# A change to a kernel

A Trainium2 kernel in Tile. Each change is traced through the code before it is run; then its result is given, and at the end why.

## The inputs

From the reference program:

~~~python
D_MODEL = 1024
BATCH = 1
SEQ = 512
DEPTH = 2
HEAD_DIM = 64
ATTN_Q_HEADS = D_MODEL // (2 * HEAD_DIM)
ATTN_KV_HEADS = max(1, ATTN_Q_HEADS // 4)
RET_HEADS = D_MODEL // (2 * HEAD_DIM)
ATTN_WIDTH = ATTN_Q_HEADS * HEAD_DIM
KV_WIDTH = ATTN_KV_HEADS * HEAD_DIM
RET_WIDTH = RET_HEADS * HEAD_DIM
MIX_WIDTH = ATTN_WIDTH + RET_WIDTH
IN_SPLITS = (ATTN_WIDTH,
             ATTN_WIDTH + KV_WIDTH,
             ATTN_WIDTH + 2 * KV_WIDTH,
             ATTN_WIDTH + 2 * KV_WIDTH + RET_WIDTH,
             ATTN_WIDTH + 2 * KV_WIDTH + 2 * RET_WIDTH,
             ATTN_WIDTH + 2 * KV_WIDTH + 3 * RET_WIDTH)
IN_WIDTH = ATTN_WIDTH + 2 * KV_WIDTH + 4 * RET_WIDTH
WINDOW = 128
ATTN_BLOCK = 128
RET_CHUNK = 128
ROPE_THETA = 10000.0
RET_THETA = 10000.0
D_FF = ((8 * D_MODEL // 3 + 127) // 128) * 128
LN_EPS = 1e-5
GN_EPS = 1e-6
DEEPNORM_ALPHA = (2 * DEPTH) ** 0.25
DEEPNORM_BETA = (8 * DEPTH) ** -0.25
_drawn_inputs = setup_inputs
def setup_inputs(seed: int = 0) -> dict:
    key = jax.random.key(seed)
    ks = jax.random.split(key, 16)
    f32 = jnp.float32
    x = jax.random.normal(ks[0], (BATCH, SEQ, D_MODEL), f32)
    col_scale = jnp.concatenate([
        jnp.ones((ATTN_WIDTH + KV_WIDTH,), f32),
        jnp.full((KV_WIDTH,), DEEPNORM_BETA, f32),
        jnp.ones((2 * RET_WIDTH,), f32),
        jnp.full((RET_WIDTH,), DEEPNORM_BETA, f32),
        jnp.ones((RET_WIDTH,), f32)])
    w_in = jax.random.normal(ks[1], (DEPTH, D_MODEL, IN_WIDTH), f32) * (D_MODEL ** -0.5) * col_scale
    w_out = jax.random.normal(ks[2], (DEPTH, MIX_WIDTH, D_MODEL), f32) * (MIX_WIDTH ** -0.5) * DEEPNORM_BETA
    attn_sinks = 0.5 * jax.random.normal(ks[3], (DEPTH, ATTN_Q_HEADS), f32)
    ffn1_w_gu = jax.random.normal(ks[4], (DEPTH, D_MODEL, 2 * D_FF), f32) * (D_MODEL ** -0.5) * DEEPNORM_BETA
    ffn1_w_down = jax.random.normal(ks[5], (DEPTH, D_FF, D_MODEL), f32) * (D_FF ** -0.5) * DEEPNORM_BETA
    ffn2_w_gu = jax.random.normal(ks[6], (DEPTH, D_MODEL, 2 * D_FF), f32) * (D_MODEL ** -0.5) * DEEPNORM_BETA
    ffn2_w_down = jax.random.normal(ks[7], (DEPTH, D_FF, D_MODEL), f32) * (D_FF ** -0.5) * DEEPNORM_BETA
    ln1_g = 1.0 + 0.02 * jax.random.normal(ks[8], (DEPTH, D_MODEL), f32)
    ln1_b = 0.02 * jax.random.normal(ks[9], (DEPTH, D_MODEL), f32)
    ln2_g = 1.0 + 0.02 * jax.random.normal(ks[10], (DEPTH, D_MODEL), f32)
    ln2_b = 0.02 * jax.random.normal(ks[11], (DEPTH, D_MODEL), f32)
    ln3_g = 1.0 + 0.02 * jax.random.normal(ks[12], (DEPTH, D_MODEL), f32)
    ln3_b = 0.02 * jax.random.normal(ks[13], (DEPTH, D_MODEL), f32)
    return {"x": x, "w_in": w_in, "w_out": w_out, "attn_sinks": attn_sinks,
            "ffn1_w_gu": ffn1_w_gu, "ffn1_w_down": ffn1_w_down,
            "ffn2_w_gu": ffn2_w_gu, "ffn2_w_down": ffn2_w_down,
            "ln1_g": ln1_g, "ln1_b": ln1_b, "ln2_g": ln2_g, "ln2_b": ln2_b,
            "ln3_g": ln3_g, "ln3_b": ln3_b}
def setup_inputs(seed=0):
    import zlib
    import numpy as np
    out = dict(_drawn_inputs(seed))
    spreads = {}
    factors = {}
    for name, (base, spread) in spreads.items():
        noise = np.random.default_rng([zlib.crc32(name.encode()), seed]).standard_normal(out[name].shape)
        drawn = base * np.exp(spread * noise) if base else spread * noise
        out[name] = __import__('jax').numpy.asarray(drawn.astype(out[name].dtype))
    for name, factor in factors.items():
        out[name] = (out[name] * factor).astype(out[name].dtype)
    return out
~~~

## The kernel

This version passes the check below.

~~~python
import math
from contextlib import ExitStack
import concourse.bass as bass
from concourse import mybir
from concourse.masks import make_identity
F32 = mybir.dt.float32
F32R = mybir.dt.float32r
AF = mybir.ActivationFunctionType
ALU = mybir.AluOpType
AX = mybir.AxisListType
PSUM = bass.MemoryType.PSUM
DEPTH = 2
SEQ = 512
D = 1024
DFF = 2816
P = 128
KC = D // P
NFP = DFF // 256
NF = DFF // P
NT = SEQ // P
HD = 64
ALPHA = (2 * DEPTH) ** 0.25
LN_EPS = 1e-5
GN_EPS = 1e-6
SCALE = HD ** -0.5
TAIL = 4
SEVEN = (2, 3, 4, 5, 6, 7, 8, 9, 10)
UBUFS = 6
LOOK = 6
DELAY = (4, 3, 9, 9)
QA, KA, VA, QR, KR, VR, GR = 0, 512, 640, 768, 1280, 1792, 2304
NOSYNC = mybir.DependencyInfo(mybir.DependencyClass.NoSync, mybir.DependencyReason.DATA)
class Weights:
    def __init__(self, T, items):
        self.T, self.items = T, items
        self.emitted = self.taken = self.out = 0
        self.ready = []
        self.raws, self.nraw = {}, 0
    def pump(self):
        while self.emitted < len(self.items) and self.emitted < self.taken + LOOK:
            raw, load, pool, cut = self.items[self.emitted]
            if pool is None and self.out >= UBUFS:
                return
            self.load(raw, load)
            if pool is None:
                self.out += 1
                hi, lo = self.T.units()
            else:
                hi, lo = pool()
            self.ready.append(cut(self.raws[raw], hi, lo))
            self.emitted += 1
            for r2, l2, _, _ in self.items[self.emitted :]:
                if r2 != raw:
                    self.load(r2, l2)
                    break
    def load(self, raw, fn):
        if raw not in self.raws:
            self.raws[raw] = fn()
    def take(self):
        self.out += 1
        return self.T.units()
    def get(self):
        self.pump()
        self.taken += 1
        return self.ready.pop(0)
    def done(self, n=1):
        self.out -= n
        self.pump()
class Trunk:
    def __init__(self, tc, ctx):
        self.tc, self.nc = tc, tc.nc
        self.n = 0
        self.now = 0
        self.tasks = []
        nc = self.nc
        self.base = ctx.enter_context(tc.tile_pool(name="base", bufs=1))
        self.rawp = ctx.enter_context(tc.tile_pool(name="rawp", bufs=2))
        self.unit = ctx.enter_context(tc.tile_pool(name="unit", bufs=UBUFS))
        self.small = ctx.enter_context(tc.tile_pool(name="small", bufs=4))
        self.psum = ctx.enter_context(tc.tile_pool(name="psum", bufs=8, space=PSUM))
        self.ident = self.base.tile([P, P], F32, name="ident")
        make_identity(nc, self.ident)
        self.mhalf = self.base.tile([P, 8], F32, name="mhalf")
        nc.vector.memset(self.mhalf, -0.5)
        self.xh = self.base.tile([P, KC, SEQ], F32R, name="xh")
        self.xl = self.base.tile([P, KC, SEQ], F32R, name="xl")
        self.Y = self.base.tile([P, NT, D], F32, name="Y")
    def spawn(self, gen, delay=0):
        task = [self.now + delay, gen]
        self.tasks.append(task)
        return task
    def run(self, task):
        w = next(task[1], None)
        if w is None:
            self.tasks.remove(task)
            return False
        task[0] = self.now + w
        return True
    def step(self):
        self.now += 1
        for task in list(self.tasks):
            while task in self.tasks and task[0] <= self.now:
                self.run(task)
    def finish(self, tasks):
        for task in tasks:
            while task in self.tasks:
                self.run(task)
    def nm(self, s):
        self.n += 1
        return f"{s}_{self.n}"
    def ps(self):
        return self.psum.tile([P, 512], F32, tag="ps", name=self.nm("ps"))
    def raw(self):
        return self.rawp.tile([P, 2048], F32, tag="raw", name=self.nm("raw"))
    def units(self, pool=None, tag="u", bufs=None):
        pool = pool or self.unit
        kw = {} if bufs is None else {"bufs": bufs}
        hi = pool.tile([P, 1024], F32R, tag=tag + "h", name=self.nm("uh"), **kw)
        lo = pool.tile([P, 1024], F32R, tag=tag + "l", name=self.nm("ul"), **kw)
        return hi, lo
    def split(self, hi, lo, src):
        self.nc.scalar.copy(hi, src)
        self.nc.vector.tensor_sub(lo, src, hi.bitcast(F32))
    def mm3(self, out, a, b, start, stop):
        (ah, al), (bh, bl) = a, b
        mm = self.nc.tensor.matmul
        mm(out, ah, bh, start=start, stop=False)
        mm(out, ah, bl, start=False, stop=False)
        mm(out, al, bh, start=False, stop=stop)
    def chain(self, ins, prev):
        if prev is not None:
            self.tc.add_manual_dep(ins.ins, prev.ins.name, NOSYNC, reason="bank order")
        return ins
    def cols_item(self, w, c0, key):
        def load():
            v = self.raw().rearrange("p (k c) -> p k c", k=KC)
            self.nc.sync.dma_start(v, w[:, c0 : c0 + 256].rearrange("(k p) c -> p k c", p=P))
            return v
        def cut(c):
            def go(v, hi, lo):
                hv, lv = (t.rearrange("p (k c) -> p k c", k=KC) for t in (hi, lo))
                self.split(hv, lv, v[:, :, c * P : (c + 1) * P])
                return hv, lv
            return go
        return [(key, load, None, cut(c)) for c in range(2)]
    def pair_item(self, w, c0, key):
        load = self.cols_item(w, c0, key)[0][1]
        def cut(c):
            def go(v, hi, lo):
                r = v[:, :, c * P : (c + 1) * P].rearrange("p k (h i e) -> p k h i e", h=2, e=2)
                h5, l5 = (t.rearrange("p (k h e i) -> p k h e i", k=KC, h=2, e=2) for t in (hi, lo))
                for e in range(2):
                    self.split(h5[:, :, :, e, :], l5[:, :, :, e, :], r[:, :, :, :, e])
                return [t.rearrange("p (k c) -> p k c", k=KC) for t in (hi, lo)]
            return go
        return [(key, load, None, cut(c)) for c in range(2)]
    def heads_item(self, w, cp, key):
        def load():
            v = self.raw().rearrange("p (k v e) -> p k v e", k=KC, v=2)
            for kv in range(2):
                c0 = QA + kv * 256 + cp * P
                self.nc.sync.dma_start(v[:, :, kv, :], w[:, c0 : c0 + P].rearrange("(k p) c -> p k c", p=P))
            return v
        def cut(c):
            def go(v, hi, lo):
                h4, l4 = (t.rearrange("p (k v e) -> p k v e", k=KC, v=2) for t in (hi, lo))
                self.split(h4, l4, v[:, :, :, c * HD : (c + 1) * HD])
                return [t.rearrange("p (k c) -> p k c", k=KC) for t in (hi, lo)]
            return go
        return [(key, load, None, cut(c)) for c in range(2)]
    def wide_item(self, w, c0, kh, key):
        def load():
            v = self.raw().rearrange("p (k c) -> p k c", k=4)
            self.nc.sync.dma_start(v, w[kh * 512 : (kh + 1) * 512, c0 : c0 + 512].rearrange("(k p) c -> p k c", p=P))
            return v
        def cut(j):
            def go(v, hi, lo):
                hv, lv = (t.rearrange("p (k c) -> p k c", k=2) for t in (hi, lo))
                self.split(hv, lv, v[:, 2 * j : 2 * j + 2, :])
                return hv, lv
            return go
        return [(key, load, None, cut(j)) for j in range(2)]
    def rows_item(self, w, r0, key, pools, heads=False):
        def load():
            v = self.raw().rearrange("p (c n) -> p c n", c=2)
            if heads:
                for kv in range(2):
                    q0 = kv * 256 + r0 // 2
                    self.nc.sync.dma_start(v[kv * HD : (kv + 1) * HD],
                                           w[q0 : q0 + P, :].rearrange("(c p) n -> p c n", p=HD))
            else:
                self.nc.sync.dma_start(v, w[r0 : r0 + 256, :].rearrange("(c p) n -> p c n", p=P))
            return v
        def cut(c):
            def go(v, hi, lo):
                self.split(hi, lo, v[:, c, :])
                return hi, lo
            return go
        return [(key, load, pools[c], cut(c)) for c in range(2)]
    def seven_items(self, a, u):
        sums = {}
        def blocks(v):
            h = KC // 2
            return v[:, :h, :P], v[:, h:, :P], v[:, :h, P:], v[:, h:, P:]
        def wide(t):
            return t.rearrange("p (k c) -> p k c", k=KC)
        def first(v, hi, lo):
            hv, lv = wide(hi), wide(lo)
            self.split(hv, lv, v[:, :, :P])
            return hv, lv
        def s12(q):
            def go(v, hi, lo):
                s = sums[q] = self.gpool.tile([P, 4, KC // 2, P], F32, tag="S", name=self.nm("S"), bufs=2)
                a11, a12, a21, a22 = blocks(v)
                self.nc.vector.tensor_add(s[:, 0], a21, a22)
                self.nc.vector.tensor_sub(s[:, 1], s[:, 0], a11)
                hv, lv = wide(hi), wide(lo)
                self.split(hv, lv, s[:, 0:2].rearrange("p s k c -> p (s k) c"))
                return hv, lv
            return go
        def s34(q):
            def go(v, hi, lo):
                s = sums[q]
                a11, a12, a21, a22 = blocks(v)
                self.nc.vector.tensor_sub(s[:, 2], a11, a21)
                self.nc.vector.tensor_sub(s[:, 3], a12, s[:, 1])
                hv, lv = wide(hi), wide(lo)
                self.split(hv, lv, s[:, 2:4].rearrange("p s k c -> p (s k) c"))
                return hv, lv
            return go
        def last(v, hi, lo):
            hv, lv = wide(hi), wide(lo)
            for i, r in enumerate((self.W.raws[a[0][0]], v)):
                ks = slice(i * (KC // 2), (i + 1) * (KC // 2))
                self.split(hv[:, ks], lv[:, ks], blocks(r)[3])
            return hv, lv
        (ka, la, _, _), (ku, lu, _, _) = a[0], u[0]
        return [(ka, la, None, first), (ka, la, None, s12(0)), (ka, la, None, s34(0)), (ku, lu, None, last),
                (ku, lu, None, first), (ku, lu, None, s12(1)), (ku, lu, None, s34(1))]
    def ffn_items(self, gu, down, key):
        items = []
        for fp in range(NFP):
            a = self.cols_item(gu, fp * 256, (key, "a", fp))
            u = self.cols_item(gu, DFF + fp * 256, (key, "u", fp))
            items += self.seven_items(a, u) if fp in SEVEN else a + u
        for fp in range(NFP):
            late = [self.tail_units if fp * 2 + c >= NF - TAIL else None for c in range(2)]
            items += self.rows_item(down, fp * 256, (key, "d", fp), late)
        return items
    def mix_items(self, w_in, w_out, key):
        items = self.cols_item(w_in, KA, (key, "kv"))
        for cp in range(2):
            items += self.heads_item(w_in, cp, (key, "q", cp))
        for kh in range(2):
            items += self.wide_item(w_in, VR, kh, (key, "vr", kh))
        for pp in range(2):
            k = self.pair_item(w_in, KR + pp * 256, (key, "kr", pp))
            q = self.pair_item(w_in, QR + pp * 256, (key, "qr", pp))
            items += k + q
        for kh in range(2):
            items += self.wide_item(w_in, GR, kh, (key, "gr", kh))
        for j in range(4):
            items += self.rows_item(w_out, j * 256, (key, "o", j), [self.out_units if j < 2 else None] * 2, j < 2)
        return items
    def proj(self, out, u, t0, t1):
        hv, lv = u
        for k in range(KC):
            self.mm3(out, (hv[:, k, :], lv[:, k, :]),
                     (self.xh[:, k, t0:t1], self.xl[:, k, t0:t1]), k == 0, k == KC - 1)
            if k == KC - 1 or (k == KC // 2 - 1 and t1 - t0 == SEQ):
                yield
    def projs(self, *args):
        for _ in self.proj(*args):
            self.step()
    def proj_tok(self, out, us, t):
        ts = slice(t * P, (t + 1) * P)
        for k in range(KC):
            hv, lv = us[k // 2]
            self.mm3(out, (self.xh[:, k, ts], self.xl[:, k, ts]), (hv[:, k % 2, :], lv[:, k % 2, :]),
                     k == 0, k == KC - 1)
            if k % 4 == 3:
                self.step()
    def to_xT(self, src, t, c0, dst=None):
        nc = self.nc
        xh, xl = dst or (self.xh, self.xl)
        b = self.ps()
        for c in range(4):
            nc.tensor.transpose(b[:, c * P : (c + 1) * P], src[:, c * P : (c + 1) * P], self.ident)
        bv = b.rearrange("p (c t) -> p c t", c=4)
        ts = slice(t * P, (t + 1) * P)
        self.split(xh[:, c0 : c0 + 4, ts], xl[:, c0 : c0 + 4, ts], bv)
    def y_to_xT(self, t):
        self.to_xT(self.Y[:, t, :512], t, 0)
        self.to_xT(self.Y[:, t, 512:], t, 4)
        yield 0
    def load_ln(self, pool, g, b, tag="ln"):
        gb = pool.tile([P, 2, D], F32, tag=tag, name=self.nm("ln"))
        self.nc.sync.dma_start(gb[:, 0, :], g.partition_broadcast(P))
        self.nc.sync.dma_start(gb[:, 1, :], b.partition_broadcast(P))
        return gb[:, 0, :], gb[:, 1, :]
    def norm(self, t, halves, gb, out=None, delay=4):
        nc = self.nc
        g, b = gb
        y = self.Y[:, t, :]
        st = self.small.tile([P, 2, 6], F32, tag="st", name=self.nm("st"))
        for h in range(2):
            hs = slice(h * 512, (h + 1) * 512)
            nc.vector.scalar_tensor_tensor(out=y[:, hs], in0=y[:, hs], scalar=ALPHA, in1=halves[h],
                                           op0=ALU.mult, op1=ALU.add)
            nc.vector.bn_stats(out=st[:, h, :], in_=y[:, hs])
        mv = self.small.tile([P, 2], F32, tag="mv", name=self.nm("mv"))
        nc.vector.bn_aggr(out=mv, in_=st)
        ve = self.small.tile([P, 1], F32, tag="ve", name=self.nm("ve"))
        nc.vector.tensor_scalar_add(ve, mv[:, 1:2], LN_EPS)
        rs = self.small.tile([P, 1], F32, tag="rs", name=self.nm("rs"))
        nc.gpsimd.tensor_tensor(out=rs, in0=ve, in1=self.mhalf[:, 0:1], op=ALU.pow)
        nc.vector.scalar_tensor_tensor(out=y, in0=y, scalar=mv[:, 0:1], in1=g, op0=ALU.subtract, op1=ALU.mult)
        parts = [slice(0, D)] if out is None else [slice(0, 512), slice(512, D)]
        for hs in parts:
            nc.vector.scalar_tensor_tensor(out=y[:, hs], in0=y[:, hs], scalar=rs, in1=b[:, hs],
                                           op0=ALU.mult, op1=ALU.add)
            if out is not None:
                nc.sync.dma_start(out[t * P : (t + 1) * P, hs], y[:, hs])
        if out is None:
            self.pend.append(self.spawn(self.y_to_xT(t), delay))
    def tail_units(self):
        return self.units(self.fpool, "tl", TAIL)
    def ffn(self, g, b, out=None):
        nc, tc, W = self.nc, self.tc, self.W
        with ExitStack() as ctx:
            hpool = ctx.enter_context(tc.tile_pool(name=self.nm("ffnh"), bufs=1))
            gctx = ExitStack()
            gp = self.gpool = gctx.enter_context(tc.tile_pool(name=self.nm("ffng"), bufs=1))
            hT = hpool.tile([P, NF, SEQ], F32, name=self.nm("hT"))
            H = KC // 2
            Th = gp.tile([P, 4, H, 256], F32R, name=self.nm("Th"))
            Tl = gp.tile([P, 4, H, 256], F32R, name=self.nm("Tl"))
            def sums_of_x():
                x = hT[:, NF - KC :, :]
                B = [[x[:, i * H : (i + 1) * H, j * 256 : (j + 1) * 256] for j in range(2)] for i in range(2)]
                for i in range(2):
                    ks = slice(i * H, (i + 1) * H)
                    for j in range(2):
                        ts = slice(j * 256, (j + 1) * 256)
                        nc.vector.tensor_add(B[i][j], self.xh[:, ks, ts].bitcast(F32), self.xl[:, ks, ts].bitcast(F32))
                        yield 1
                for i, (dst, p_, q_) in enumerate(((B[0][0], B[0][1], B[0][0]), (B[0][1], B[1][1], B[0][1]),
                                                   (B[1][1], B[1][1], B[0][0]), (B[1][0], B[1][0], B[1][1]))):
                    nc.vector.tensor_sub(dst, p_, q_)
                    self.split(Th[:, i], Tl[:, i], dst)
                    yield 1
            def product(out, u, ui, b):
                for k in range(H):
                    self.mm3(out, (u[0][:, ui * H + k, :], u[1][:, ui * H + k, :]),
                             (b[0][:, k, :], b[1][:, k, :]), k == 0, k == H - 1)
            def xb(i, j):
                return [v[:, i * H : (i + 1) * H, j * 256 : (j + 1) * 256] for v in (self.xh, self.xl)]
            def tb(i):
                return Th[:, i], Tl[:, i]
            T1, T3, T2, T4 = (tb(i) for i in range(4))
            def seven(u0, getu, q, u22):
                w, x, y, z = (self.ps() for _ in range(4))
                lo, hi = slice(0, 256), slice(256, 512)
                C = gp.tile([P, 5, 256], F32, tag="C", name=self.nm("C"), bufs=2)
                p1 = gp.tile([P, 256], F32, tag="p1", name=self.nm("p1"), bufs=2)
                t = gp.tile([P, 512], F32, tag="t2", name=self.nm("t2"), bufs=2)
                two = lambda v: v.rearrange("p (b c) -> p b c", b=2)
                product(w[:, lo], u0, 0, xb(0, 0))
                nc.scalar.copy(p1, w[:, lo])
                product(x[:, hi], u0, 1, xb(1, 0))
                W.done()
                self.step()
                us = getu()
                product(y[:, lo], us, 0, T1)
                product(x[:, lo], us, 1, T2)
                W.done()
                self.step()
                nc.vector.tensor_add(C[:, 0:2], p1[:, None, :].to_broadcast([P, 2, 256]), two(x))
                us = getu()
                product(y[:, hi], us, 0, T3)
                nc.vector.tensor_add(two(t), C[:, 0:1, :].to_broadcast([P, 2, 256]), two(y))
                product(z[:, lo], us, 1, xb(1, 1))
                W.done()
                self.step()
                nc.vector.tensor_add(C[:, 4], t[:, hi], y[:, lo])
                u22 = u22 or getu()
                product(z[:, hi], u22, q, T4)
                self.step()
                nc.vector.tensor_add(C[:, 2:4], two(t), two(z))
                return C[:, 1:5].rearrange("p b c -> p (b c)"), u22
            def glu7(fp):
                a, u22 = seven(W.get(), W.get, 0, None)
                nc.scalar.activation(a, a, AF.Silu)
                u, _ = seven(W.get(), W.get, 1, u22)
                W.done()
                nc.vector.scalar_tensor_tensor(out=hT[:, 2 * fp : 2 * fp + 2, :].rearrange("p f t -> p (f t)"), in0=u,
                                               scalar=0.5, in1=a, op0=ALU.mult, op1=ALU.mult)
            def gate(f, a, u, t0, t1):
                sa = gp.tile([P, 512], F32, tag="t2", name=self.nm("t2"), bufs=2)
                nc.scalar.activation(sa[:, : t1 - t0], a[:, : t1 - t0], AF.Silu)
                nc.vector.scalar_tensor_tensor(out=hT[:, f, t0:t1], in0=u[:, : t1 - t0], scalar=0.5,
                                               in1=sa[:, : t1 - t0], op0=ALU.mult, op1=ALU.mult)
            def glu(au, f, t0, t1):
                a, u = self.ps(), self.ps()
                self.projs(a[:, : t1 - t0], au[0], t0, t1)
                self.projs(u[:, : t1 - t0], au[1], t0, t1)
                gate(f, a, u, t0, t1)
            for fp in range(NFP):
                if fp == 0:
                    us = [W.get() for _ in range(6)]
                    au = [(us[0], us[2]), (us[1], us[3])]
                    self.finish(self.pend[:2])
                    more = []
                    for t0 in (0, 256):
                        for c in range(2):
                            glu(au[c], c, t0, t0 + 256)
                            if t0:
                                W.done(2)
                        self.finish(self.pend[2:])
                        if not t0:
                            xs = self.spawn(sums_of_x(), 1)
                        self.pend = []
                        more.append(self.ps())
                        self.projs(more[-1][:, :256], us[4], t0, t0 + 256)
                    W.done()
                    continue
                if fp == 1:
                    a1, u0 = us[5], W.get()
                    for i in range(2):
                        t0 = i * 256
                        u = self.ps()
                        self.projs(u[:, :256], u0, t0, t0 + 256)
                        gate(2, more[i], u, t0, t0 + 256)
                    W.done()
                    u1 = W.get()
                    glu((a1, u1), 3, 0, SEQ)
                    W.done(2)
                    continue
                if fp == NFP - 1:
                    early = W.take()
                    hv = [v.rearrange("p (f t) -> p f t", f=2) for v in early]
                    self.split(hv[0], hv[1], hT[:, 0:2, :])
                if fp in SEVEN:
                    self.finish([xs])
                    glu7(fp)
                    continue
                a0, a1, u0 = W.get(), W.get(), W.get()
                glu((a0, u0), fp * 2, 0, SEQ)
                W.done(2)
                u1 = W.get()
                glu((a1, u1), fp * 2 + 1, 0, SEQ)
                W.done(2)
            gctx.close()
            pool = self.fpool = ctx.enter_context(tc.tile_pool(name=self.nm("ffnd"), bufs=1))
            acc = [[self.ps() for _ in range(2)] for _ in range(NT)]
            def halves():
                for f in range(2):
                    yield hv[0][:, f, :], hv[1][:, f, :]
                for f in range(2, NF):
                    hh = pool.tile([P, 512], F32R, tag="hh", name=self.nm("hh"), bufs=TAIL)
                    hl = pool.tile([P, 512], F32R, tag="hl", name=self.nm("hl"), bufs=TAIL)
                    self.split(hh, hl, hT[:, f, :])
                    yield hh, hl
            def down(f, u, h, t, q):
                ts = slice(t * P, (t + 1) * P)
                hs = slice(q * 512, (q + 1) * 512)
                self.mm3(acc[t][q], (h[0][:, ts], h[1][:, ts]), (u[0][:, hs], u[1][:, hs]), f == 0, f == NF - 1)
            split = halves()
            ahead = [next(split), next(split)]
            for f in range(NF - TAIL):
                if f == NF // 3:
                    gb = self.load_ln(pool, g, b)
                u, h = W.get(), ahead.pop(0)
                ahead.append(next(split))
                for t in range(NT):
                    for q in range(2):
                        down(f, u, h, t, q)
                    if t % 2:
                        self.step()
                W.done(2 if f == 1 else 1)
            ahead += list(split)
            us = [W.get() for _ in range(TAIL)]
            self.pend = []
            for t in range(NT):
                for q in range(2):
                    for i in range(TAIL):
                        down(NF - TAIL + i, us[i], ahead[i], t, q)
                    self.step()
                self.norm(t, acc[t], gb, out, DELAY[t])
    def big(self, shape, dt=F32):
        return self.mpool.tile(shape, dt, tag="t4k", name=self.nm("b"), bufs=8)
    def out_units(self):
        return self.big([P, 1024], F32R), self.big([P, 1024], F32R)
    def tmp(self, tag, bufs, dt=F32):
        return self.cpool.tile([P, 512], dt, tag=tag, name=self.nm(tag), bufs=bufs)
    def mixer(self, sinks, cst, g, b):
        nc, tc, W = self.nc, self.tc, self.W
        with ExitStack() as ctx:
            cp = self.cpool = ctx.enter_context(tc.tile_pool(name=self.nm("mixc"), bufs=1))
            pool = self.mpool = ctx.enter_context(tc.tile_pool(name=self.nm("mix"), bufs=1))
            self.c = {}
            c = self.c
            def const(name, tag=None):
                ap = cst[name]
                c[name] = cp.tile(list(ap.shape), F32, tag=tag or name, name=self.nm(name))
                nc.sync.dma_start(c[name], ap)
            const("ropeC", "cos")
            const("ropeS", "sin")
            for name in ("band", "causal", "diag", "rsc"):
                const(name)
            sk = c["sk"] = cp.tile([P, 8], F32, name=self.nm("sk"))
            nc.sync.dma_start(sk, sinks.partition_broadcast(P))
            c["nsk"] = cp.tile([P, 8], F32, name=self.nm("nsk"))
            nc.vector.tensor_scalar_mul(c["nsk"], sk, -1.0)
            self.kT = [self.tmp("qk", 6, F32R) for _ in range(2)]
            vaT = self.tmp("rr", 7)
            va = self.va = [cp.tile([P, 2, NT, P], F32R, name=self.nm("va")) for _ in range(2)]
            self.qT = [[self.big([P, 2, SEQ], F32R) for _ in range(2)] for _ in range(2)]
            for v in va:
                for kv in range(2):
                    nc.gpsimd.memset(v[:, kv, :, (1 - kv) * HD : (2 - kv) * HD].bitcast(F32), 0.0)
            self.O = pool.tile([P, NT, 512], F32, name=self.nm("O"))
            yah = pool.tile([P, 4, SEQ], F32R, name=self.nm("yah"))
            yal = pool.tile([P, 4, SEQ], F32R, name=self.nm("yal"))
            self.ya = (yah, yal)
            vr = self.vr = pool.tile([P, NT, 512], F32, tag="vr", name=self.nm("vr"))
            def emit_T(kind, u, t0, t1):
                n = t1 - t0
                b_ = self.ps()
                self.projs(b_[:, :n], u, t0, t1)
                C, S = c["ropeC"][:, t0:t1], c["ropeS"][:, t0:t1]
                if kind == "v":
                    nc.scalar.copy(vaT[:, t0:t1], b_[:, :n])
                    return
                r_ = self.tmp("rr", 7)
                self.rotate(r_[:, :n], b_, C, S, n)
                if kind == "k":
                    hi, lo = (x[:, t0:t1] for x in self.kT)
                else:
                    hi, lo = (x[:, kind % 2, t0:t1] for x in self.qT[kind // 2])
                self.split(hi, lo, r_[:, :n])
            first = [(kind, W.get()) for kind in ("k", "v", 0, 1, 2)]
            self.finish(self.pend[:2])
            for kind, u in first:
                if kind in (1, 2):
                    self.finish([self.pend[1 + kind]])
                emit_T(kind, u, 0, 256)
            self.pend = []
            for kind, u in first:
                emit_T(kind, u, 256, SEQ)
                W.done()
            emit_T(3, W.get(), 0, SEQ)
            W.done()
            const("retC", "cos")
            const("retS", "sin")
            b_ = self.ps()
            for n in range(NT):
                nc.tensor.transpose(b_[:, n * P : (n + 1) * P], vaT[:, n * P : (n + 1) * P], self.ident)
            for kv in range(2):
                cs = slice(kv * HD, (kv + 1) * HD)
                self.split(va[0][:, kv, :, cs], va[1][:, kv, :, cs], b_.rearrange("p (n c) -> p n c", n=NT)[:, :, cs])
            att, ret = [], []
            us = [W.get() for _ in range(4)]
            for t in range(NT):
                acc = self.ps()
                self.proj_tok(acc, us, t)
                if t == 0:
                    for n in range(NT):
                        rec = {}
                        for kv in range(2):
                            att.append(self.spawn(self.attention(n, kv, rec), 2 * (2 * n + kv)))
                nc.scalar.copy(vr[:, t, :], acc)
            W.done(4)
            for pp in range(2):
                kq = [[None, None], [None, None]]
                for i in range(2):
                    for cc in range(2):
                        b_ = self.ps()
                        self.projs(b_, W.get(), 0, SEQ)
                        W.done()
                        dst = self.tmp("qk", 6)
                        self.rotate(dst, b_, c["retC"], c["retS"], SEQ)
                        kq[cc][i] = dst
                        if i:
                            ret.append(self.spawn(self.retention(pp * 2 + cc, kq[cc][1], kq[cc][0]), 2))
            us = [W.get() for _ in range(4)]
            gates = []
            for t in range(NT):
                acc = self.ps()
                self.proj_tok(acc, us, t)
                sg = self.tmp("rr", 7)
                nc.scalar.activation(sg, acc, AF.Silu)
                gates.append(sg)
                if t == 2:
                    self.finish(att)
                    self.finish(ret)
                    gb = self.load_ln(pool, g, b, "vr")
            W.done(4)
            def gated(t):
                nc.vector.tensor_mul(gates[t], gates[t], self.O[:, t, :])
                yield 0
                self.to_xT(gates[t], t, 0)
            gd = [self.spawn(gated(0), 0)]
            self.finish(gd)
            gd = [None] + [self.spawn(gated(t), 4 * (t - 1) + 1) for t in range(1, NT)]
            wo = [W.get() for _ in range(8)]
            self.pend = []
            for t in range(NT):
                acc = [self.ps() for _ in range(2)]
                ts = slice(t * P, (t + 1) * P)
                for j in range(8):
                    if j == 4 and t:
                        self.finish([gd[t]])
                    yh, yl = self.ya if j < 4 else (self.xh, self.xl)
                    cc = j % 4
                    for h in range(2):
                        hs = slice(h * 512, (h + 1) * 512)
                        self.mm3(acc[h], (yh[:, cc, ts], yl[:, cc, ts]), (wo[j][0][:, hs], wo[j][1][:, hs]),
                                 j == 0, j == 7)
                    if j % 2:
                        self.step()
                self.norm(t, acc, gb)
            W.done(4)
    def rotate(self, dst, src, C, S, n):
        nc = self.nc
        sw = self.tmp("sw", 2)
        for q in range(4):
            o = q ^ 1
            nc.scalar.copy(sw[q * 32 : q * 32 + 32, :n], src[o * 32 : o * 32 + 32, :n])
        nc.vector.tensor_mul(dst, src[:, :n], C)
        nc.gpsimd.tensor_mul(sw[:, :n], sw[:, :n], S)
        nc.vector.tensor_add(dst, dst, sw[:, :n])
    def attention(self, n, kv, rec):
        nc = self.nc
        c = self.c
        k0 = max(n - 1, 0) * P
        nk = (n + 1) * P - k0
        nb = nk // P
        ns = slice(n * P, (n + 1) * P)
        pr = slice(kv * HD, (kv + 1) * HD)
        hs = slice(kv * 4, kv * 4 + 4)
        den = self.small.tile([P, 4], F32, tag="den", name=self.nm("den"))
        s = self.big([P, 4, 2 * P])
        for c2 in range(2):
            sb = self.ps().rearrange("p (c k) -> p c k", c=2)
            q, k = self.qT[c2], self.kT
            for cc in range(2):
                self.mm3(sb[:, cc, :nk], (q[0][pr, cc, ns], q[1][pr, cc, ns]),
                         (k[0][pr, k0 : k0 + nk], k[1][pr, k0 : k0 + nk]), True, True)
            nc.vector.tensor_tensor(out=s[:, c2 * 2 : c2 * 2 + 2, :nk], in0=sb[:, :, :nk],
                                    in1=c["band"][:, None, 2 * P - nk :].to_broadcast([P, 2, nk]), op=ALU.min)
        m = self.small.tile([P, 4], F32, tag="m", name=self.nm("m"))
        nc.vector.tensor_reduce(out=m, in_=s[:, :, :nk], op=ALU.max, axis=AX.X)
        nc.vector.scalar_tensor_tensor(out=m, in0=m, scalar=-SCALE, in1=c["nsk"][:, hs], op0=ALU.mult, op1=ALU.min)
        es = self.small.tile([P, 4], F32, tag="es", name=self.nm("es"))
        nc.vector.tensor_add(es, m, c["sk"][:, hs])
        for cc in range(4):
            nc.scalar.activation(s[:, cc, :nk], s[:, cc, :nk], AF.Exp, bias=m[:, cc : cc + 1], scale=SCALE,
                                 accum_out=den[:, cc : cc + 1])
        nc.scalar.activation(es, es, AF.Exp)
        nc.vector.tensor_add(den, den, es)
        nc.vector.reciprocal(den, den)
        for cc in range(4):
            nc.scalar.activation(s[:, cc, :nk], s[:, cc, :nk], AF.Copy, scale=den[:, cc : cc + 1])
        yield 3
        pT = [self.big([P, 2, 512], F32R) for _ in range(2)]
        for kb in range(nb):
            tb = self.ps()
            for cc in range(4):
                nc.tensor.transpose(tb[:, cc * P : (cc + 1) * P], s[:, cc, kb * P : (kb + 1) * P], self.ident)
            self.split(pT[0][:, kb, :], pT[1][:, kb, :], tb)
        yield 1
        if kv == 0:
            rec["yb"] = self.ps()
        yb = rec["yb"]
        for kb in range(nb):
            blk = n - nb + 1 + kb
            self.mm3(yb, (self.va[0][:, kv, blk, :], self.va[1][:, kv, blk, :]), (pT[0][:, kb, :], pT[1][:, kb, :]),
                     kv == 0 and kb == 0, kv == 1 and kb == nb - 1)
        if kv == 1:
            self.split(self.ya[0][:, :, ns], self.ya[1][:, :, ns], yb.rearrange("p (c q) -> p c q", c=4))
    def retention(self, p, qT, kT):
        nc = self.nc
        c, vr, O = self.c, self.vr, self.O
        cj, wk, wq, g128 = (c["rsc"][:, i, :] for i in range(4))
        hp = slice(2 * p, 2 * p + 2)
        ST = []
        for h in range(2):
            pr = slice(h * HD, (h + 1) * HD)
            sb = self.ps()
            for n in range(NT):
                ns = slice(n * P, (n + 1) * P)
                nc.tensor.matmul(sb[:, ns], kT[pr, ns], qT[pr, ns], start=True, stop=True)
            st = self.tmp("rr", 7).rearrange("p (n i) -> p n i", n=NT)
            nc.vector.scalar_tensor_tensor(out=st, in0=sb.rearrange("p (n i) -> p n i", n=NT),
                                           scalar=cj[:, 2 * p + h : 2 * p + h + 1],
                                           in1=c["causal"][:, None, :].to_broadcast([P, NT, P]),
                                           op0=ALU.mult, op1=ALU.mult)
            ST.append(st)
        kb = self.ps()
        for n in range(NT - 1):
            ns = slice(n * P, (n + 1) * P)
            nc.tensor.transpose(kb[:, ns], kT[:, ns], self.ident)
        N3 = (NT - 1) * P
        kw = self.tmp("rr", 7)[:, :N3]
        nc.vector.tensor_tensor(out=kw.rearrange("p (n h e) -> p n h e", n=NT - 1, h=2),
                                in0=kb[:, :N3].rearrange("p (n h e) -> p n h e", n=NT - 1, h=2),
                                in1=wk[:, None, hp, None].to_broadcast([P, NT - 1, 2, HD]), op=ALU.mult)
        yield 1
        kvb = self.ps()
        for n in range(NT - 1):
            ns = slice(n * P, (n + 1) * P)
            nc.tensor.matmul(kvb[:, ns], kw[:, ns], vr[:, n, p * P : (p + 1) * P], start=True, stop=True)
        st = self.tmp("rr", 7)[:, :N3].rearrange("p (n e) -> p n e", n=NT - 1)
        nc.vector.tensor_tensor(out=st, in0=kvb[:, :N3].rearrange("p (n e) -> p n e", n=NT - 1),
                                in1=c["diag"][:, None, :].to_broadcast([P, NT - 1, P]), op=ALU.mult)
        for n in range(1, NT - 1):
            nc.vector.scalar_tensor_tensor(out=st[:, n, :], in0=st[:, n - 1, :], scalar=g128[:, p : p + 1],
                                           in1=st[:, n, :], op0=ALU.mult, op1=ALU.add)
        yield 1
        ob = self.ps()
        prev = None
        for n in range(NT):
            ns = slice(n * P, (n + 1) * P)
            if n:
                ins = nc.tensor.matmul(ob[:, ns], qT[:, ns], st[:, n - 1, :], start=True, stop=False)
                prev = self.chain(ins, prev)
            for h in range(2):
                o0 = n * P + h * HD
                ins = nc.tensor.matmul(ob[:, o0 : o0 + HD], ST[h][:, n, :],
                                       vr[:, n, p * P + h * HD : p * P + (h + 1) * HD],
                                       start=n == 0, stop=n == 0 or h == 1)
                prev = self.chain(ins, prev)
        G = 2 * NT
        oc = self.tmp("rr", 7).rearrange("p (n h e) -> p n h e", n=NT, h=2)
        nc.vector.tensor_tensor(out=oc, in0=ob.rearrange("p (n h e) -> p n h e", n=NT, h=2),
                                in1=wq[:, None, hp, None].to_broadcast([P, NT, 2, HD]), op=ALU.mult)
        ocg = oc.rearrange("p n h e -> p (n h) e")
        mu = self.small.tile([P, G], F32, tag="gmu", name=self.nm("gmu"))
        nc.vector.tensor_reduce(out=mu, in_=ocg, op=ALU.add, axis=AX.X)
        nc.vector.tensor_scalar_mul(mu, mu, 1.0 / HD)
        nc.vector.tensor_tensor(out=ocg, in0=ocg, in1=mu[:, :, None].to_broadcast([P, G, HD]), op=ALU.subtract)
        sq = self.tmp("rr", 7).rearrange("p (g e) -> p g e", g=G)
        nc.scalar.activation(sq, ocg, AF.Square)
        yield 1
        var = self.small.tile([P, G], F32, tag="gvar", name=self.nm("gvar"))
        nc.vector.tensor_reduce(out=var, in_=sq, op=ALU.add, axis=AX.X)
        nc.vector.tensor_scalar(out=var, in0=var, scalar1=1.0 / HD, scalar2=GN_EPS, op0=ALU.mult, op1=ALU.add)
        nc.gpsimd.tensor_tensor(out=var, in0=var, in1=self.mhalf[:, :G], op=ALU.pow)
        nc.vector.tensor_tensor(out=O[:, :, p * P : (p + 1) * P].rearrange("p n (h e) -> p n h e", h=2), in0=oc,
                                in1=var.rearrange("p (n h) -> p n h", n=NT)[:, :, :, None].to_broadcast([P, NT, 2, HD]),
                                op=ALU.mult)
def build(tc, x, w_in, w_out, sinks, f1gu, f1d, f2gu, f2d, l1g, l1b, l2g, l2b, l3g, l3b, cst, out):
    with ExitStack() as ctx:
        T = Trunk(tc, ctx)
        nc = tc.nc
        def load_x(t):
            nc.sync.dma_start(T.Y[:, t, :], x[0, t * P : (t + 1) * P, :])
        load_x(0)
        load_x(1)
        T.pend = [T.spawn(T.y_to_xT(t), DELAY[3]) for t in range(NT)]
        T.finish(T.pend[:2])
        items = []
        for l in range(DEPTH):
            items += T.ffn_items(f1gu[l], f1d[l], (l, 0))
            items += T.mix_items(w_in[l], w_out[l], (l, 1))
            items += T.ffn_items(f2gu[l], f2d[l], (l, 2))
        T.W = Weights(T, items)
        for i in (0, 2):
            T.W.load(items[i][0], items[i][1])
        load_x(2)
        load_x(3)
        for l in range(DEPTH):
            T.ffn(l1g[l], l1b[l])
            T.mixer(sinks[l], cst, l2g[l], l2b[l])
            T.ffn(l3g[l], l3b[l], out[0] if l == DEPTH - 1 else None)
def tables():
    import numpy as np
    f = np.float32
    pos = np.arange(SEQ, dtype=f)
    rope_f = f(10000.0) ** (-np.arange(0, HD, 2, dtype=f) / f(HD))
    ret_f = f(1.0) / (f(10000.0) ** np.linspace(0.0, 1.0, HD // 2, dtype=f))
    t = {}
    for nm, fr in (("rope", rope_f), ("ret", ret_f)):
        ang = (pos[:, None] * fr[None, :]).astype(f)
        c, s = np.cos(ang).T, np.sin(ang).T
        t[nm + "C"] = np.concatenate([c, c, c, c], 0)
        t[nm + "S"] = np.concatenate([-s, s, -s, s], 0)
    i, j = np.arange(P)[:, None], np.arange(P)[None, :]
    big = np.finfo(f).max
    t["band"] = np.concatenate([np.where(j > i, big, -big), np.where(j <= i, big, -big)], 1)
    t["causal"] = (j >= i).astype(f)
    t["diag"] = ((i // HD) == (j // HD)).astype(f)
    lg = np.log1p(-np.exp2(-5.0 - np.arange(8, dtype=np.float64)))
    a = np.arange(P, dtype=np.float64)[:, None]
    r = np.zeros((P, 4, 8))
    r[:, 0] = np.exp(-(a + 1.0) * lg) * SCALE
    r[:, 1] = np.exp((P - 1.0 - a) * lg) * SCALE
    r[:, 2] = np.exp((a + 1.0) * lg)
    g = np.exp(P * lg)
    for p in range(4):
        r[:HD, 3, p], r[HD:, 3, p] = g[2 * p], g[2 * p + 1]
    t["rsc"] = r
    return {n: np.ascontiguousarray(v, dtype=f) for n, v in t.items()}
_INS = ['x', 'w_in', 'w_out', 'attn_sinks', 'ffn1_w_gu', 'ffn1_w_down', 'ffn2_w_gu', 'ffn2_w_down',
        'ln1_g', 'ln1_b', 'ln2_g', 'ln2_b', 'ln3_g', 'ln3_b']
_OUTS = [((1, SEQ, D), 'float32')]
def kernel(**inputs):
    import numpy as _np
    import concourse.bacc as _bacc
    import concourse.tile as _tile
    from concourse import mybir as _mybir
    from concourse.bass_utils import run_bass_kernel_spmd as _run
    nc = _bacc.Bacc("TRN2", target_bir_lowering=False, num_devices=1, dynamic_dma_scratch_size=1024)
    arrays, args, cst = {}, [], {}
    for name in _INS:
        a = _np.ascontiguousarray(inputs[name])
        arrays[f"in_{name}_dram"] = a
        args.append(nc.dram_tensor(f"in_{name}_dram", a.shape, _mybir.dt.from_np(a.dtype), kind="ExternalInput").ap())
    for name, a in tables().items():
        arrays[f"c_{name}_dram"] = a
        cst[name] = nc.dram_tensor(f"c_{name}_dram", a.shape, _mybir.dt.from_np(a.dtype), kind="ExternalInput").ap()
    out = nc.dram_tensor("out_0_dram", _OUTS[0][0], F32, kind="ExternalOutput").ap()
    with _tile.TileContext(nc) as tc:
        build(tc, *args, cst, out)
    r = _run(nc, [arrays], core_ids=[0])
    return r.results[0]["out_0_dram"]
~~~

## The check

Each version is built for the chip and then run in the instruction-level simulator with its race detector on. The run must end, and the outputs must be finite and agree with the reference within bounds. A version can fail by a data race, a semaphore race, a deadlock, NaN or inf, wrong values, a read of memory that it has not written, or a refusal by the build. The simulator fills memory that was never written with NaN and refuses most reads of bytes that still belong to an earlier tile. Tile gives a tile its slot at its first write; tiles of one tag take their slots in the order in which the code first writes them, while other ready work may be reordered; a deadlock over slots is found when the kernel is built. The race detector takes semaphore waits and drains, with what follows from them, as order. Queue order serves between TensorE's matmuls and transposes, except in the row-tile case below; on another engine it does not order a compute instruction's write after an earlier compute instruction's read, whatever the distance. It also counts as data races, when nothing orders them, two engines on one PSUM bank and 32-partition quadrant, reads included; two matmuls from different row tiles of one tiling mode into one bank and quadrant; and two Pool instructions in which different Q7 cores both read or both write the same 16 partitions, the cores being counted from each operand's start partition. A wait on an engine's compute instruction covers its earlier compute instructions. Most reads of SBUF or PSUM bytes last written under another tensor's name are refused, padding included.

## Change 1, to the kernel above

~~~diff
--- before.py
+++ after.py
@@ -71,7 +71,9 @@
         self.tc, self.nc = tc, tc.nc
         self.n = 0
         self.now = 0
+        self.pin = True
         self.tasks = []
+        self.later = []
         nc = self.nc
         self.base = ctx.enter_context(tc.tile_pool(name="base", bufs=1))
         self.rawp = ctx.enter_context(tc.tile_pool(name="rawp", bufs=2))
@@ -119,8 +121,11 @@
         lo = pool.tile([P, 1024], F32R, tag=tag + "l", name=self.nm("ul"), **kw)
         return hi, lo
     def split(self, hi, lo, src):
-        self.nc.scalar.copy(hi, src)
-        self.nc.vector.tensor_sub(lo, src, hi.bitcast(F32))
+        a = self.nc.scalar.copy(hi, src)
+        b = self.nc.vector.tensor_sub(lo, src, hi.bitcast(F32))
+        if self.pin:
+            self.tc.keep_in_program_order(a)
+            self.tc.keep_in_program_order(b)
     def mm3(self, out, a, b, start, stop):
         (ah, al), (bh, bl) = a, b
         mm = self.nc.tensor.matmul
@@ -134,7 +139,12 @@
     def cols_item(self, w, c0, key):
         def load():
             v = self.raw().rearrange("p (k c) -> p k c", k=KC)
-            self.nc.sync.dma_start(v, w[:, c0 : c0 + 256].rearrange("(k p) c -> p k c", p=P))
+            src = w[:, c0 : c0 + 256].rearrange("(k p) c -> p k c", p=P)
+            if self.pin:
+                self.later.append(lambda: self.nc.sync.dma_start(v[:, :, P:], src[:, :, P:]))
+                self.nc.sync.dma_start(v[:, :, :P], src[:, :, :P])
+            else:
+                self.nc.sync.dma_start(v, src)
             return v
         def cut(c):
             def go(v, hi, lo):
@@ -408,6 +418,7 @@
             for fp in range(NFP):
                 if fp == 0:
                     us = [W.get() for _ in range(6)]
+                    self.pin = False
                     au = [(us[0], us[2]), (us[1], us[3])]
                     self.finish(self.pend[:2])
                     more = []
@@ -768,6 +779,8 @@
         T.W = Weights(T, items)
         for i in (0, 2):
             T.W.load(items[i][0], items[i][1])
+        for fn in T.later:
+            fn()
         load_x(2)
         load_x(3)
         for l in range(DEPTH):
~~~

### Trace

1. The hunks, in order.
 - `Trunk.__init__`: adds `self.pin = True` and the list `self.later = []`. No memory is touched.
 - `split`: the ScalarE copy to `hi` and the VectorE subtract to `lo` are kept as `a` and `b`. While `pin` holds, both go to `self.tc.keep_in_program_order`.
 - `cols_item.load`: while `pin` holds, the `[P, 8, 256]` raw tile (tag `raw`, two slots of 8 KiB per partition) gets only `v[:, :, :P]` by DMA at once. The DMA for `v[:, :, P:]` becomes a closure in `self.later`. Otherwise there is one whole DMA.
 - `ffn`, `fp == 0`: `self.pin = False` after the six `W.get()` calls.
 - `build`: after the two early `T.W.load` calls, each closure in `T.later` is called, before `load_x(2)`.

2. The `split` hunk. Each call still makes one copy and one subtract, with the same operands. The subtract reads `hi.bitcast(F32)`, which is what the copy wrote.
 The pinned calls are those of `T.finish(T.pend[:2])` and of the first pump. They come in the order transposes of x tiles 0 and 1, then weight cuts.
 Can keeping program order invert a dependence? The x splits need `load_x(0)` and `load_x(1)`, which are traced earlier. Each weight cut needs a raw tile whose load call is traced earlier. Every producer therefore precedes its consumer in program order, and no cycle is formed from these lines.
 The body of `keep_in_program_order` is left out, so nothing rests on it.

3. The two early loads. `items` starts with layer 0's `ffn_items`, in which fp 0 and 1 are not in `SEVEN`:
 - indices 0 and 1 are key a0 (cuts 0 and 1);
 - 2 and 3 are u0;
 - 4 and 5 are a1;
 - 6 and 7 are u1;
 - 8 onward is the seven-item group of fp 2.

 `for i in (0, 2)` loads a0 and u0. `pin` is True, so each writes columns 0..127 of every k block and appends one closure. `T.later` then has 2 entries.

4. The flush. `for fn in T.later: fn()` runs both closures.
 Does a closure bind the wrong `v` or `src`? Both are locals of that call of `load`, so each call has its own cell. The first closure writes a0's `v[:, :, P:]` and the second writes u0's.
 Each half is `[128, 8, 128]` fp32 with 512-byte runs on both sides. The halves are disjoint, and both are written under the tile's own name. HBM to SBUF from the SP queue is an ordinary load.
 a0 and u0 are complete. The list is not cleared, and this loop is the only caller of its entries in the printed code.

5. Which loads happen after the flush while `pin` is still True? The flag drops only after `us = [W.get() for _ in range(6)]`. The first `get` calls `pump` with `emitted = taken = out = 0` and `LOOK = UBUFS = 6`. By hand:
 - Item 0 (a0): already in `raws`. Its cut reads `v[:, :, 0:128]`. The look-ahead finds u0, which is loaded. `out` is 1, `emitted` 1.
 - Item 1 (a0): its cut reads `v[:, :, 128:256]`, written by the flush. The look-ahead is again u0.
 - Item 2 (u0): its cut reads the first half. The look-ahead over `items[3:]` skips u0 and finds a1, so `self.load` calls a1's `load`. `pin` is True: only `v[:, :, :P]` is issued and a third closure is appended.
 - Item 3 (u0): its cut reads the flushed second half. a1 is already in `raws`.
 - Item 4 (a1): its cut reads a1's first half, which is written. The look-ahead finds u1, and its load also issues only the first half and appends a fourth closure.
 - Item 5 (a1): `out` is 5, below 6, and `emitted` 5 is below 6, so it is emitted.

6. Item 5 in detail. Its cut is `self.split(hv, lv, v[:, :, c * P : (c + 1) * P])` with c = 1, so the ScalarE copy reads `v[:, :, 128:256]` of the a1 raw tile.
 Who wrote those bytes under that name? The only candidate is the third closure in `T.later`. `build` ran its loop before the first `T.ffn` call, and `load`, `pump`, `get` and `ffn` never call the list. `W.load` does not load a1 again either, since `if raw not in self.raws` is then false. No DMA for that half exists in the program.

7. What do those bytes hold? `rawp` has `bufs=2`. a0 takes one slot and u0 the other, so a1 is the third tile of tag `raw` and takes a0's slot at its first write, after both a0 cuts have read it.
 Its first-half DMA covers, in each 1 KiB k block, only the first 512 bytes. The other 512 bytes of each of the eight blocks still hold a0's second-half weights, last written under the earlier tile's name.
 The copy of item 5 reads exactly these. This is neither a stale-order question nor a race: no schedule puts a write of a1's name there.

8. Does u1 meet the same fate? After the first pump `out` is 6, so the remaining five `get` calls emit nothing: `pool is None and self.out >= UBUFS` returns. `pin` then becomes False.
 u1 has already been loaded by half at item 4, and item 7's cut of its second half would read u0's old bytes. That comes later than item 5.
 From fp 2 on the loads run with `pin` False and are whole.

9. Could something else stop the program earlier? The a1 load waits for a0's release, which needs the cuts of items 0 and 1. These need the two a0 DMAs, issued earlier on the same SP queue, and unit slots, of which six pairs are free. u1's load waits likewise on the u0 cuts.
 Nothing there waits on item 5's output, so no slot cycle closes before the bad read.
 The half-tile operands are legal for SP and SBUF. The added pool space is zero.

10. Weighing. The early pair a0 and u0 is sound, closed by the loop over `T.later`. The look-ahead loads of a1 and u1 fall in the window between that loop and `self.pin = False`, so their second halves are deferred to a list that nobody drains again.
 Item 5's ScalarE copy of `v[:, :, 128:256]` is certain on every schedule and comes first. The forecast is a refused read of bytes that still belong to the earlier raw tile a0.

Verdict before the run: it reads memory that it has not written, or goes out of bounds (chance of passing: 2 in 100).

### Result

The version read memory that it had not written, or went out of bounds.

~~~text
RuntimeError: Attempt to read data for sbuf tensor raw_18_139 (id: 22) accessed memory that's potentially conflicting with
  - raw_5_110 (line 116, 
~~~

## Trying a fix

Steps 5 to 7 found this. Counting `nm` calls makes `raw_18` the a1 tile and `raw_5` a0, whose bytes item 5 reads. The message is cut after `line 116`. The repair tried here is to load a1, and likewise u1 (step 8), whole once the flush is past.

~~~diff
--- before.py
+++ after.py
@@ -141,5 +141,5 @@
             v = self.raw().rearrange("p (k c) -> p k c", k=KC)
             src = w[:, c0 : c0 + 256].rearrange("(k p) c -> p k c", p=P)
-            if self.pin:
+            if self.later is not None:
                 self.later.append(lambda: self.nc.sync.dma_start(v[:, :, P:], src[:, :, P:]))
                 self.nc.sync.dma_start(v[:, :, :P], src[:, :, :P])
@@ -782,4 +782,5 @@
         for fn in T.later:
             fn()
+        T.later = None
         load_x(2)
         load_x(3)
~~~

After the flush `T.later` is None, so a1, u1 and every later `cols_item` load issue one whole DMA; a0 and u0 keep their two halves, and the pinning of `split` stays. No tile or byte of space is added. The remaining risk is a second fault hidden behind the read, likely only from `keep_in_program_order`, whose body is not printed; its pinned calls already built and followed their producers. Chance of passing: 93 in 100.

The patched version passed the check.

The run confirms that the refused read is gone and that nothing it hid stops the program; the patched version was not run on a chip. The patch cures the fault: the missing halves of a1 and u1 are now loaded, each within one whole DMA. It adds no order. It gives up only the half-by-half loads of these two tiles; a0 and u0 keep theirs, and the pinning in `split` stays.

## Why change 1 failed

A raw tile loaded while deferral is on has its second half written only if its closure in `T.later` is called after that load. The rule comes from `cols_item`, which appends the closure, and from the one loop in `build` that calls it. Before the change, one whole DMA per raw tile in `cols_item` protected these cuts.

A chip would be harmed too (not run). By the code, `hv, lv` of a1's second cut would be split from a0's columns 128..255, giving finite wrong gate weights for `glu((a1, u1), 3, 0, SEQ)`.

The trace in hindsight. Step 6 decided it, with step 5's hand run of the pump showing that a1's load falls after the flush and before `self.pin = False`; both hold. The message bears out step 7's slot claim. Step 8's second fault, u1 loaded by half, was not reached in the failing run; the patched version does not have it, since `T.later` is None when u1 is loaded. Step 2 names the unseen body of `keep_in_program_order` and rests nothing on it; the patched version still makes those calls while `pin` is True, and it passes.

To carry over. When a change splits a load and defers one part to a list, run the look-ahead by hand and check that every load made while deferral is on is followed by a flush before its deferred bytes are read. Where the list is flushed only once, no load may defer a part between that flush and the point where deferral is turned off; a later flush before the read would also do.
